# A change to a kernel

A Trainium2 kernel in raw Bass. Each change is traced through the code before it is run; then its result is given, and at the end why.

## The inputs

From the reference program:

~~~python
D_MODEL = 1024
BATCH = 1
SEQ = 256
DEPTH = 2
MIX_WIDTH = D_MODEL
GDN_HEADS = 4
GDN_HEAD_DIM = 128
GDN_WIDTH = GDN_HEADS * GDN_HEAD_DIM
GDN_CONV = 4
GDN_CHUNK = 64
NSA_HEADS = 8
NSA_KV_HEADS = 2
NSA_HEAD_DIM = 64
NSA_WIDTH = NSA_HEADS * NSA_HEAD_DIM
NSA_KV_WIDTH = NSA_KV_HEADS * NSA_HEAD_DIM
CMP_LEN = 32
CMP_STRIDE = 16
CMP_HIDDEN = 2 * NSA_HEAD_DIM
SEL_BLOCK = 64
N_SELECT = 16
WINDOW = 512
Q_BLOCK = 128
ROPE_THETA = 500000.0
ROT_DIM = NSA_HEAD_DIM // 4
D_FF = 2816
N_ADA = 9
NORM_EPS = 1e-6
IN_SIZES = (3 * GDN_WIDTH, GDN_WIDTH, GDN_HEADS, GDN_HEADS,
            NSA_WIDTH, NSA_KV_WIDTH, NSA_KV_WIDTH, NSA_KV_WIDTH,
            NSA_KV_WIDTH, NSA_KV_WIDTH, NSA_KV_WIDTH, 3 * NSA_HEADS)
IN_WIDTH = sum(IN_SIZES)
N_MIXERS = 2
N_META = 16
BLOCK = 128
EPS = 1e-6
NEG_INF = -1e30
FOX_HEADS = 16
FOX_HEAD_DIM = D_MODEL // FOX_HEADS
FOX_IN = 3 * D_MODEL + FOX_HEADS
FOX_FORGET_BIAS = 2.0
HG_HEADS = 8
HG_KEY_DIM = 128
N_GROUPS = 4
TOP_K = 2
def setup_inputs(seed=0):
    out = dict(first_inputs(seed))
    for name, value in second_inputs(seed + 1).items():
        if name != "x":
            out[name + "_2"] = value
    return out
def setup_inputs(seed=0):
    import zlib
    import numpy as np
    out = dict(_drawn_inputs(seed))
    spreads = {}
    factors = {'norm_g': 2.789,
     'gdn_norm_g': 5.031,
     'cmp_pe_k': 4.696,
     'nsa_norm_g': 4.081,
     'fox_norm_2': 3.613,
     'fox_b_f_2': 2.75,
     'fox_q_norm_2': 4.021,
     'fox_k_norm_2': 7.068,
     'hg_norm_2': 3.996,
     'hg_b_f_2': 64.0,
     'hg_lb_logits_2': 2.976,
     'hg_o_norm_2': 14.468,
     'moe_b_grp_2': 23.765,
     'moe_b_rt_2': 16.221,
     'moe_norm_2': 6.003}
    for name, (base, spread) in spreads.items():
        noise = np.random.default_rng([zlib.crc32(name.encode()), seed]).standard_normal(out[name].shape)
        drawn = base * np.exp(spread * noise) if base else spread * noise
        out[name] = jnp.asarray(drawn.astype(out[name].dtype))
    for name, factor in factors.items():
        out[name] = (out[name] * factor).astype(out[name].dtype)
    return out
~~~

## The kernel

This version passes the check below. Parts that the changes do not touch are left out, as marked.

~~~python
import itertools
from contextlib import ExitStack
import numpy as np
import concourse.bass as bass
from concourse import mybir
P = 128
D = 1024
KC = D // P
T1 = 256
META = 16
T2 = T1 + META
DEPTH = 2
NADA = 9 * D // P
GH = 4
# ... lines 15 to 25 left out
RING = 8
# ... lines 27 to 40 left out
    at, out = 0, {}
# ... lines 42 to 48 left out
VEC, NVEC = layout([("c", KC), ("ada_b", DEPTH * NADA), ("norm_g", DEPTH * 3 * KC), ("final_g", KC),
# ... lines 50 to 62 left out
FFN_SHARE = {(0, 0): (ADA_FIRST, 16), (0, 1): (32, 16), (1, 0): (48, 16), (1, 1): (68, 4)}
MIX_FIRST = (24, 28)
MIX_ADA = ((1, 1, 2, 2, 1, 1), (1, 1, 1, 1, 0, 0))
MIX_ORDER = (8, 9, 10, 11, 12, 13, 0, 1, 2, 3, 4, 5, 6, 7)
def ada_share(l, i, step):
    first, n = FFN_SHARE[l, i]
# ... lines 69 to 74 left out
def mix_share(l, p):
    first = MIX_FIRST[l] + sum(MIX_ADA[l][:p])
# ... lines 77 to 84 left out
    for st in stages:
# ... lines 86 to 137 left out
def releases(plan):
    count = dict(up_done=0, y_done=0, ada_rows=0, ada_acc=0, proj_done=0, xu=0, xd=0)
    out = []
    for s in plan:
# ... lines 142 to 151 left out
        elif s[0] == "edown":
            name, n = "xd", 1
            count[name] += 2 if s[2:4] == (1, 0) else 0
        elif s[0] == "hgin":
            out.append(("proj_done", count["proj_done"] + HG_LAST[s[1]]))
            count["proj_done"] += HG_LAST[-1] if s[1] == 15 else 0
# ... lines 158 to 163 left out
        else:
            name, n = "proj_done", slab_jobs(s)
        count[name] += n
# ... lines 167 to 173 stand in the diff
    out = []
    if st[0] == "mix":
        out += [("nq", c, c // 2, c % 2 * P, "act") for c in range(4)]
        out += [("nk", 0, 2, 0, "act"), ("vc", 0, 2, P, "act")]
        for i, slab in ((1, 3), (2, 4)):
# ... lines 179 to 182 left out
        out += qkv(0, 6) + qkv(2, 7) + [("cmp", c, 8 + c, 0, "act") for c in range(2)]
        out += [("gc", 0, 9, 0, "dve"), ("gr", 0, 9, 0, "dve"), ("gr", 1, 9, 0, "dve")]
        out += qkv(4, 10) + [("ct", 0, 10, 0, "act")] + qkv(6, 11) + [("cw", 0, 11, 0, "act")]
# ... lines 186 to 193 stand in the diff
            out += [("fv", (g, t), 3 * g + 2, 0, "act") for t in range(3)]
        out += [("half", c, 12 + c // 2, c % 2 * P, "dve") for c in range(KC)]
        out += [("out", c, 12 + c // 2, c % 2 * P, "dve") for c in range(KC)]
    elif st[0] == "hg":
        out += [("hq", c, c // 2, c % 2 * P, "act") for c in range(2 * KC)]
        value = lambda t: [("hv", (i, t), 8 + i, 0, "act") for i in range(4)]
        gate = lambda c0: [("hgate", c, 12 + c // 2, c % 2 * P, "act") for c in range(c0, c0 + 4)]
# ... lines 201 to 207 left out
    for st in stages:
# ... lines 209 to 215 left out
def x_written(stages):
    out, steps, jobs, dve_jobs, h = [("x_in", 32)], 0, 0, 0, 0
    for st in stages:
# ... lines 219 to 224 left out
        elif st[0] in ("mix", "fox", "hg"):
            dve_jobs += sum(j[4] == "dve" for j in stage_jobs(st))
            out.append(("proj_dve", dve_jobs))
# ... lines 228 to 344 left out
def build(nc, ap, stages, marks):
    plan = slab_plan(stages)
    free, arrive = releases(plan), arrivals(plan)
    with ExitStack() as ctx:
        sb = lambda name, shape, dt=F32: ctx.enter_context(nc.sbuf_tensor(name, shape, dt))
# ... lines 350 to 357 left out
        sq = sb("sq", [P, KC, T2])
# ... lines 359 to 365 left out
        ps = ctx.enter_context(nc.psum_tensor("ps", [P, 8, 512], F32))
        col = lambda name, i=0, n=1: vec[:, VEC[name][0] + i:VEC[name][0] + i + n]
        cst = lambda name, i=0, n=P: const[:, CONST[name][0] + i:CONST[name][0] + i + n]
        ident, ones, upper = cst("ident"), cst("ones"), cst("upper")
        eps = cst("eps", 0, 1)
        def view(at, *shape, whole=arena):
            n = int(np.prod(shape))
            v = whole[:, at:at + n]
            if len(shape) == 1:
                return v
            names = "abcd"[:len(shape)]
            return v.rearrange(f"p ({' '.join(names)}) -> p {' '.join(names)}", **dict(zip(names, shape)))
# ... lines 378 to 403 left out
        def _(sp):
            sp.dma_start(vec[:], ap["vec"]).then_inc(s["consts"], 16)
            sp.dma_start(const[:], ap["const"]).then_inc(s["consts"], 16)
            sp.dma_start(x[:, :, META:T2], ap["xT"].rearrange("p (k n) -> p k n", k=KC)).then_inc(s["x_in"], 16)
            sp.dma_start(x[:, :, 0:META], ap["metaT"].rearrange("p (k n) -> p k n", k=KC)).then_inc(s["x_in"], 16)
# ... lines 409 to 435 left out
            sp.dma_start(ap["outT"].rearrange("p (k n) -> p k n", k=KC), x[:, :, META:T2]).then_inc(s["out_done"], 16)
            sp.wait_ge(s["out_done"], 16)
        def stepper(engine, l=None, path="sparse"):
            eng = {"pe": nc.tensor, "act": nc.scalar, "dve": nc.vector}[engine]
            name = (lambda e: e + "_step") if l is None else (lambda e: f"{path}_{e}{l}")
            def mark(ins, *key):
                marks.put(name(engine), key)
                ins.then_inc(s[name(engine)], 1)
            def await_(other, *key):
                eng.wait_ge(s[name(other)], marks.value(name(other), key))
# ... lines 446 to 448 left out
        bank = lambda i, n=512: ps[:, i, 0:n]
        xs = lambda n: x[:, :, T2 - n:T2]
        QI, QO, ZS, NQK, VC, KC2, VT, SMALL = 0, 3108, 6180, 7204, 8996, 9252, 10276, 10788
# ... lines 452 to 455 left out
        VB, KBE, KD, DECT, LL, QE, TT, OT, NW, STATE, VN = (11300, 12324, 13348, 14372, 15396, 16420, 17444, 18468,
# ... lines 457 to 459 left out
        TT, OT, NW, STATE, VN = 11300, 12324, 13348, 13860, 7204
        ATT = DECT
# ... lines 462 to 486 left out
        before = lambda q, e: sum(j[4] == e for j in jobs[:job_at[q]])
# ... lines 488 to 554 left out
        def norm_of(st):
            if st[0] == "ffn" or st[0] == "mix":
                l, i = st[1], (1 if st[0] == "mix" else 2 * st[2])
                m = lambda j: (lambda k: mod[:, l, (3 * i + j) * KC + k:(3 * i + j) * KC + k + 1])
                return T1, m(1), m(0)
            name, at = {"final": ("final_g", 0), "fox": ("fox_g", 0), "hg": ("hg_g", 0)}.get(st[0], ("moe_g", None))
            at = KC * st[1] if at is None else at
            return (T1 if st[0] == "final" else T2), (lambda k: col(name, at + k)), None
        def gate_col(l, i, k):
            return mod[:, l, (3 * i + 2) * KC + k:(3 * i + 2) * KC + k + 1]
        def sum_slab(eng, steps, i, n):
# ... lines 566 to 568 left out
            wt = slab_view(i)
            for k in range(KC):
                if k == 0:
                    ins = nc.vector.tensor_scalar(acc[:, n % 4, :], wt[:, 0, :], cond[:, 0:1], None, ALU.mult)
                else:
                    ins = nc.vector.scalar_tensor_tensor(out=acc[:, n % 4, :], in0=wt[:, k, :], scalar=cond[:, k:k + 1],
# ... lines 575 to 581 left out
        def _(pe):
# ... lines 583 to 589 left out
            def run_jobs(q, st, lo, hi, slab, job, rhs=h, h_at=None, behind=False):
                n = T1 if st[0] == "mix" else T2
                seen = None
                for i, (kind, idx, sl, c0, _) in list(enumerate(stage_jobs(st)))[lo:hi]:
                    j = job + i
                    turns = 2 if kind in ("hv", "hgate", "fq", "fv") or (st[0], kind) == ("fox", "half") else 4
                    b = j % turns
                    if sl != seen:
                        if st[0] == "mix" and 3 <= sl < 6:
                            if sl == 3:
                                pe.wait_ge(s["ada_col"], shares_before(q))
# ... lines 601 to 607 stand in the diff
                        pe.wait_ge(s[job_read[j - back][0]], job_read[j - back][1])
                    wt = slab_view(nth_slab(st, slab, sl))
                    if kind == "cmp":
                        wt = slab_view(nth_slab(st, slab, sl), 16)
                        await_("dve", q, "kp", idx)
                        for i2 in range(16):
                            mm = nc.tensor.matmul(ps[0:32, b, 0:P], kp[:, idx, i2 // 8, i2 % 8], wt[:, i2, :], start=(i2 == 0), stop=(i2 == 15))
# ... lines 615 to 617 left out
                    elif (st[0], kind) == ("fox", "half"):
                        if idx == 0:
                            await_("act", q, "y_att", 3)
                        for k in range(4):
                            mm = nc.tensor.matmul(bank(b, n), wt[:, k, c0:c0 + P], rhs[:, k, 0:n], start=(k == 0),
                                                  stop=(k == 3))
                    elif st[0] == "hg" and kind in ("half", "out"):
                        span, o = ((0, HG_CUT), bank(4 + idx % 2, HG_CUT)) if kind == "half" else ((HG_CUT, T2), bank(b, P))
                        for k in range(KC):
                            if kind == "half" and i == lo and k == 0:
                                await_("dve", q, "y_hg", 0)
                            elif kind == "out" and i == lo and k % 4 == 0:
# ... lines 630 to 635 stand in the diff
                        if idx < 2:
                            await_("dve", q, "vb", idx)
                        for k in range(4, KC):
                            mm = nc.tensor.matmul(bank(4 + idx % 2, n), wt[:, k, c0:c0 + P], rhs[:, k, 0:n],
                                                  start=(k == 4), stop=(k == KC - 1))
                    elif kind in ("vtok", "gba", "fv", "hv"):
                        t = idx if kind == "gba" else idx[1]
                        at, size = (KT1 if st[0] == "mix" else KT2)[t]
                        width = {"vtok": P, "gba": 32}.get(kind, COLS)
                        if kind == "gba":
                            wt = ring[:, nth_slab(st, slab, sl) % RING, 0:KC * 32].rearrange("p (k n) -> p k n", k=KC)
                        for k in range(KC):
                            mm = nc.tensor.matmul(ps[0:size, b, 0:width], rhs[:, k, at:at + size],
                                                  wt[:, k, c0:c0 + width], start=(k == 0), stop=(k == KC - 1))
                    else:
                        ks = range(KC)
                        if kind == "out" and st[0] in ("mix", "fox"):
                            ks = range(4) if st[0] == "mix" else range(4, KC)
                        for k in ks:
                            if h_at and i == 0:
                                pe.wait_ge(s[h_at[0]], h_at[1] + k + 1)
                            mm = nc.tensor.matmul(bank(b, n), wt[:, k, c0:c0 + P], rhs[:, k, 0:n],
                                                  start=(k == ks[0]), stop=(k == ks[-1]))
                    mm.then_inc(s["proj_done"], 1)
                    if behind:
                        ss_behind(q + 1, idx)
            def pe_l2(q, l, idx, b):
                if idx % 2 == 0:
                    await_("act", q, "sq", idx // 2)
                for c in range(2):
                    mm = nc.tensor.matmul(ps[:, b, c * T1:(c + 1) * T1], ones, sq[:, 2 * idx + c, 0:T1], start=True, stop=True)
# ... lines 667 to 670 left out
            def pe_gr(q, l, t, b):
                for i in range(GH):
                    g1 = view(SMALL + 96, 8)[:, GH * t + i:GH * t + i + 1]
                    mm = nc.tensor.matmul(ps[:, b, i * P:(i + 1) * P], g1.to_broadcast([P, P]), upper, start=True, stop=True)
                return mm
            def pe_gk(q, l, t, b):
                await_("dve", q, "unitn", 3)
                for i in range(GH):
                    mm = nc.tensor.transpose(ps[:, b, i * P:(i + 1) * P], view(QO, 12, T1)[:, 4 + i, t * P:(t + 1) * P], ident)
                return mm
            def pe_kk(q, l, t, b):
                await_("dve", q, "unitn", 3)
                for i in range(GH):
# ... lines 684 to 691 left out
            def pe_cw(q, l, idx, b):
                hc = view(HC, 2, 32)
                await_("dve", q, "hc", 1)
                nc.tensor.matmul(ps[0:64, b, 0:32], col("w2k", l * 64, 64), hc[:, 0], start=True, stop=True)
                for e in range(2):
                    mm = nc.tensor.matmul(ps[0:NCMP, b, 64 + e * 64:128 + e * 64], hc[:, 1, e * 16:e * 16 + NCMP],
                                          col("w2v", l * 64, 64), start=True, stop=True)
                return mm
            def gdn_values(q):
                await_("act", q, "qkv", 2)
                for t in range(2):
                    for i in range(GH):
                        mm = nc.tensor.transpose(ps[:, 4 + t, i * P:(i + 1) * P],
# ... lines 705 to 710 stand in the diff
                uc, tc, pc = view(UC, 8, 32), view(TC, 8, 32), view(PC, 8, 32)
                eye = cst("near", 0, 32)
                def small(b, c, p):
                    return ps[c, b, 32 * p:32 * p + 32]
                for lev in range(5):
# ... lines 716 to 739 left out
                    if lev == 2:
                        turn_outputs(q, ("mix", l))
# ... lines 742 to 744 left out
                for p in range(8):
                    for c in (0, 64):
                        mm = nc.tensor.matmul(small(1, slice(c, c + 32), p), dd[c + 32:c + 64, p, c:c + 32],
# ... lines 748 to 750 left out
                for t in range(2):
                    for i in range(GH):
# ... lines 753 to 757 left out
                for p in range(8):
                    for c in (slice(0, 32), slice(64, 96)):
                        mm = nc.tensor.matmul(small(2, c, p), tc[c, p], pc[c, p], start=True, stop=True)
                mark(mm, q, "up", 5)
                for p in range(8):
                    mm = nc.tensor.matmul(small(3, slice(32, 64), p), pc[0:32, p], tc[0:32, p], start=True, stop=True)
# ... lines 764 to 778 left out
                nw, vn, st1, att, qe = view(NW, 4, P), hid_v, view(STATE, 4, P), view(ATT, 8, P), view(QE, 8, P)
                await_("dve", q, "u", 6)
                for i in range(GH):
                    mm = nc.tensor.matmul(ps[:, 1, i * P:(i + 1) * P], kbe[:, GH + i], uu[:, GH + i],
                                          start=True, stop=True)
                mark(mm, q, "w")
                for i in range(GH):
# ... lines 786 to 788 left out
                for i in range(GH):
# ... lines 790 to 793 left out
                await_("dve", q, "att", 0)
                for i in range(GH):
                    mm = nc.tensor.matmul(ps[:, 5, i * P:(i + 1) * P], vn[:, i], att[:, i], start=True, stop=True)
                mark(mm, q, "o", 0)
                await_("act", q, "nw")
                await_("act", q, "state")
                for i in range(GH):
# ... lines 801 to 817 stand in the diff
                    mm = nc.tensor.matmul(ps[:, 4 + j // 2, j % 2 * T1:j % 2 * T1 + T1], cst("rope"), nqk[:, j],
                                          start=True, stop=True)
                    if j % 2 or j == 6:
                        mark(mm, q, "rot", j // 2)
            def attention(q, st):
                units = attn_units(st)
                pb, pt = view(PB, 2, 2, T2), view(PT, 2, 2, 3 * P)
                def scores(n):
# ... lines 826 to 830 left out
                    if st[0] == "fox" and n % 6 == 0:
                        await_("dve", q, "fn", n // 6 * 4 + 3)
                    for e in range(2):
                        o = score_bank(st, n, e, keys)[0:qn]
                        fox = st[0] == "fox"
                        mm = nc.tensor.matmul(o, qt[64 * e:64 * e + 64, at:at + qn], kk[64 * e:64 * e + 64, 0:keys],
                                              start=True, stop=not fox)
                        if fox:
# ... lines 839 to 854 left out
                def values(n):
# ... lines 856 to 861 left out
                    if st[0] == "fox" and n % 6 == 0:
# ... lines 863 to 1054 left out
            def sparse_pe(q, l, slab):
# ... lines 1056 to 1058 left out
                def up_part(e, k):
# ... lines 1060 to 1065 left out
                    for c in range(4):
                        for hh in range(2):
                            wt = slab_view(slab + up_at(e, k, hh), 4)
# ... lines 1069 to 1078 left out
                def down_part(e):
# ... lines 1080 to 1082 left out
                    for hh in range(2):
                        if e:
                            slab_here(pe, slab + down_at(e, hh))
                            wt = slab_view(slab + down_at(e, hh), 2)
                        else:
                            pe.wait_ge(s["aside_in"], 32 * (l + 1))
                            wt = aside[hh]
# ... lines 1090 to 1094 left out
                        mm.then_inc(s["xd"], 1)
# ... lines 1096 to 1146 left out
            def dense_pe(q, l, slab):
                steps = 2 * NE
                mark2, await2 = stepper("pe", l, "dense")
                def up(k):
                    ex, hh = divmod(k, 2)
                    for f in range(2):
# ... lines 1153 to 1155 left out
                        for j, b in ((0, 0), (1, 2)):
                            for kk in range(2):
# ... lines 1158 to 1160 left out
                                wt = slab_view(i, 4)
# ... lines 1162 to 1169 left out
                def down(k):
                    ex, hh = divmod(k, 2)
                    i = slab + down_at(ex, hh)
                    wt = slab_view(i, 2) if ex else aside[hh]
# ... lines 1174 to 1178 left out
                    for d in range(KC):
# ... lines 1180 to 1184 left out
                        mm.then_inc(s[f"d_y{l}" if d < KC - 1 else "xd"], 1)
# ... lines 1186 to 1238 left out
            def ada_rows(i, n, b):
# ... lines 1240 to 1242 left out
                wt = slab_view(i)
# ... lines 1244 to 1300 left out
            for q, st in enumerate(stages):
# ... lines 1302 to 1318 left out
                n_ready += KC if st[0] == "mix" else 0
                if st[0] == "final":
                    continue
                if st[0] == "ffn":
                    n_ffn += 1
                    up_split(t, slab, n, first=(t == 0), h_at=KC * (n_ffn - 1))
# ... lines 1325 to 1336 left out
                elif st[0] == "mix":
                    job = job_at[q]
                    run_jobs(q, st, 0, 14, slab, job, h_at=("h_ready", n_ready - KC))
# ... lines 1340 to 1347 left out
                    run_jobs(q, st, 14, 16, slab, job)
                    await_("dve", q, "roped", 3)
                    scores(0)
                    for n_unit in range(n_units):
                        for i in MIX_STEPS[n_unit]:
                            run_jobs(q, st, i, i + 1, slab, job)
                        if n_unit == 15:
                            taken(pe, q, "cw", 0)
                        piece(n_unit)
# ... lines 1357 to 1364 stand in the diff
                    run_jobs(q, st, 0, 4, slab, job, h_at=("h_mul", n_mul - KC))
                    fox_logits(q)
                    for d in range(3):
                        run_jobs(q, st, 4 + d, 5 + d, slab, job)
# ... lines 1369 to 1371 left out
                    run_jobs(q, st, 7, 11, slab, job)
# ... lines 1373 to 1376 left out
                    for n_unit in range(n_units + 1):
                        piece(n_unit)
                        for what, i in fox_work(n_unit):
                            if what == "j":
                                run_jobs(q, st, i, i + 1, slab, job)
                            elif what == "h":
                                run_jobs(q, st, 28 + i, 29 + i, slab, job, rhs=view(FY, KC, T2))
# ... lines 1384 to 1390 left out
                    run_jobs(q, st, 36, 44, slab, job, rhs=view(FY, KC, T2), behind=True)
                    slab += 16
                elif st[0] == "hg":
                    job = job_at[q]
                    run_jobs(q, st, 0, 16, slab, job, h_at=("h_mul", n_mul - KC))
                    hg_scan(q, st, slab, job)
                    run_jobs(q, st, 44, 52, slab, job, behind=True)
# ... lines 1398 to 1402 left out
        def _(act):
# ... lines 1404 to 1419 left out
            def take(j):
                act.wait_ge(s["proj_done"], j + 1)
# ... lines 1422 to 1438 left out
            def mix_task(q, st, i):
# ... lines 1440 to 1443 left out
                if kind in ("qkv", "z"):
                    act.wait_ge(s["proj_done"], j + 1)
                    dst = view(QI, 12, T1 + 3)[:, idx, 3:] if kind == "qkv" else view(ZS, 4, T1)[:, idx]
                    nc.scalar.copy(dst, bank(b, T1)).then_inc(s["proj_act"], 1)
                elif kind == "cmp":
                    act.wait_ge(s["proj_done"], j + 1)
                    nc.scalar.copy(z30[0:32, idx], ps[0:32, b, 0:P]).then_inc(s["proj_act"], 1)
                elif kind == "ct":
                    act.wait_ge(s["proj_done"], j + 1)
                    mark(nc.scalar.activation(view(EC, 64), ps[:, b, 0:64], ACT.Exp, scale=-1.0), q, "ec")
                    nc.scalar.copy(view(ZC, 64), ps[:, b, 0:64]).then_inc(s["proj_act"], 1)
                elif kind == "cw":
                    act.wait_ge(s["proj_done"], j + 1)
# ... lines 1457 to 1459 left out
                elif kind == "gr":
                    act.wait_ge(s["proj_done"], j + 1)
                    mark(nc.scalar.activation(view(QE, 8, P)[:, 4 * idx:4 * idx + 4],
                                              ps[:, b, :].rearrange("p (a n) -> p a n", a=4), ACT.Exp), q, "eg", idx)
                elif kind == "l2":
                    act.wait_ge(s["proj_done"], j + 1)
# ... lines 1466 to 1470 left out
            def gdn_decays(q, t):
# ... lines 1472 to 1475 left out
                else:
                    mark(nc.scalar.activation(view(SMALL + 240, 8), view(SMALL + 224, 8), ACT.Exp), q, "ed")
                mark(nc.scalar.activation(dect[:, 4 * t:4 * t + 4], dect[:, 4 * t:4 * t + 4], ACT.Exp), q, "dect", t)
                mark(nc.scalar.activation(dd[:, 4 * t:4 * t + 4], dd[:, 4 * t:4 * t + 4], ACT.Exp, scale=-1.0), q, "dd", t)
            def gdn(q, l):
# ... lines 1481 to 1485 left out
                mark(nc.scalar.activation(view(ZS, 4, T1), view(ZS, 4, T1), ACT.Silu), q, "z")
                nc.scalar.preload_act_table_set("natural_log_exp_and_others")
                uu, uc, pc = view(UU, 8, P), view(UC, 8, 32), view(PC, 8, 32)
                for lev in range(1, 5):
# ... lines 1490 to 1495 left out
                    if lev == 2:
                        take_outputs(q, ("mix", l))
# ... lines 1498 to 1500 left out
                for c in (slice(0, 32), slice(64, 96)):
# ... lines 1502 to 1508 left out
                for c in (64, 0):
                    ins = nc.scalar.activation(uu[c:c + 32, :, c + 32:c + 64], eight(2, slice(c, c + 32)), ACT.Copy, scale=-1.0)
# ... lines 1511 to 1515 left out
                four = lambda b: ps[:, b, :].rearrange("p (a n) -> p a n", a=4)
                nw, vn, st1, ot = view(NW, 4, P), hid_v, view(STATE, 4, P), view(OT, 4, T1)
                await_("pe", q, "w")
                mark(nc.scalar.activation(nw, four(1), ACT.Copy, scale=-1.0), q, "nw")
                await_("pe", q, "vn", 0)
                mark(nc.scalar.copy(vn[:, 0:4], four(2)), q, "vn", 0)
# ... lines 1522 to 1540 stand in the diff
                act.wait_ge(s["proj_act"], act_before(q) + 6)
                for c, src in enumerate((nqk[:, 4], view(VC, T1))):
                    for g in range(2):
                        nc.scalar.copy(k2[0:64, c, g, :], src[64 * g:64 * g + 64, 0::2])
                        ins = nc.scalar.copy(k2[64:128, c, g, :], src[64 * g:64 * g + 64, 1::2])
                mark(ins, q, "kc2")
            def attention(q, st):
# ... lines 1548 to 1550 left out
                scale = 0.125 if st[0] == "mix" else 1.0
                def exp(n):
# ... lines 1553 to 1556 left out
                    for e in range(2):
                        ins = nc.scalar.activation(pb[0:qn, n % 2, e, 0:keys], pb[0:qn, n % 2, e, 0:keys], ACT.Exp,
                                                   bias=stat[0:qn, n % 4, 1, e:e + 1], scale=scale,
# ... lines 1560 to 1579 left out
            def nsa_root(q):
                for i in range(2):
                    r8 = nsa_rms[:, 8 * i:8 * i + 8]
                    await_("dve", q, "oss", i)
                    mark(nc.scalar.activation(r8, r8, ACT.Ln, scale=1.0 / 64, bias=eps), q, "orms0", i)
# ... lines 1585 to 1592 left out
            def square(q, d):
                act.wait_ge(s["proj_dve"], dve_before(q) + d + 1)
# ... lines 1595 to 1597 left out
            def root(q, d):
                await_("pe", q, "fss", d)
                mark(nc.scalar.activation(sq[:, d % 8, :], bank(7, T2), ACT.Ln, scale=1.0 / FOXD, bias=eps), q, "fln", d)
                await_("act", q, "fln", d)
                mark(nc.scalar.activation(sq[:, d % 8, :], sq[:, d % 8, :], ACT.Exp, scale=-0.5), q, "frn", d)
            def value_in(q, job, i):
                idx = stage_jobs(("fox",))[i][1]
                act.wait_ge(s["proj_done"], job + i + 1)
# ... lines 1606 to 1625 left out
            def hg_act(q, job, st):
# ... lines 1627 to 1630 left out
                def take(i):
                    kind, idx, _, _, _ = stage_jobs(st)[i]
                    act.wait_ge(s["proj_done"], job + i + 1)
# ... lines 1634 to 1720 left out
                for p in range(2):
                    await_("pe", q, "hon", 1 + p)
                    v = sq[:, 4 * p:4 * p + 4, HG_CUT:T2]
                    mark(nc.scalar.activation(v, ps[:, p, :].rearrange("p (a n) -> p a n", a=4), ACT.Ln, scale=1.0 / P,
                                              bias=eps), q, "hon0", 3 + p)
# ... lines 1726 to 1734 left out
            def sparse_act(q, l):
# ... lines 1736 to 1748 left out
                def take_y(e):
                    act.wait_ge(s["xd"], 2 * NE * l + 2 * e + 2)
# ... lines 1751 to 1782 left out
            def dense_act(q, l):
                steps = 2 * NE
                mark2, await2 = stepper("act", l, "dense")
                def gates(e):
                    w(f"gb_ps{l}", e + 1, 4)
                    nc.scalar.copy(view(GBC, 2, T2)[:, e % 2], bank(6, T2)).then_inc(s[f"gb_ready{l}"], 1)
                def step(k):
# ... lines 1790 to 1793 left out
                    for f in range(2):
# ... lines 1795 to 1801 left out
                        nc.scalar.activation(sil[:, f, 0:T2], bank(f, T2), ACT.Silu).then_inc(s[f"d_silu{l}"], 1)
# ... lines 1803 to 1822 left out
            def norm_root(q, n_norm, n):
# ... lines 1824 to 1831 left out
                nc.scalar.activation(rstd[:, 0:n], rstd[:, 0:n], ACT.Exp, scale=-0.5).then_inc(s["rstd_ready"], 1)
# ... lines 1833 to 1845 left out
            nc.scalar.activation(cond[:], col("c", 0, KC), ACT.Silu).then_inc(s["cond_ready"], 1)
# ... lines 1847 to 1850 left out
            for q, st in enumerate(stages):
# ... lines 1852 to 1860 left out
                n, scale, shift = norm_of(st)
# ... lines 1862 to 1886 left out
                elif st[0] == "mix":
                    job = job_at[q]
                    qi, zs, nqk = view(QI, 12, T1 + 3), view(ZS, 4, T1), view(NQK, 7, T1)
                    def evict(i):
# ... lines 1891 to 1893 left out
                        act.wait_ge(s["proj_done"], job + i + 1)
                        dst = {"qkv": lambda: qi[:, idx, 3:], "nq": lambda: nqk[:, idx], "z": lambda: zs[:, idx],
                               "nk": lambda: nqk[:, 4 + idx], "vc": lambda: view(VC, T1)}[kind]()
                        nc.scalar.copy(dst, bank((job + i) % 4, T1)).then_inc(s["proj_act"], 1)
# ... lines 1898 to 1902 left out
                    mark(nc.scalar.activation(view(SMALL + 128, 2, 28), view(SMALL, 2, 32)[:, :, 0:28], ACT.Exp,
                                              scale=-1.0), q, "sg")
# ... lines 1905 to 1954 left out
                elif st[0] == "hg":
# ... lines 1956 to 1959 left out
        def _(dve):
# ... lines 1961 to 1973 left out
            def conv(q, l, c):
                qi, qo = view(QI, 12, T1 + 3), view(QO, 12, T1)
                for tap in range(4):
                    tapw = col("conv", (4 * l + tap) * 12 + c)
# ... lines 1978 to 1993 left out
                mark(nc.vector.reciprocal(ec, ec), q, "ecr", c)
                await_("dve", q, "ecr", c)
                mark(nc.vector.tensor_tensor(view(HC, 2, 32)[:, c], zc, ec, ALU.mult), q, "hc", c)
# ... lines 1997 to 2003 stand in the diff
                                                             op0=ALU.mult, op1=ALU.add)
                    else:
                        ins = nc.vector.tensor_tensor(xd, src, xd, ALU.add)
                    ins.then_inc(s["proj_dve"], 1)
            def gdn_gates(q, l):
                ba, u8, sp, na = view(SMALL, 2, 32), view(SMALL + 184, 2, 4), view(SMALL + 192, 2, 4), view(SMALL + 204, 2, 4)
                dtb = col("dt", l * GH, GH).rearrange("p (a n) -> p a n", a=1).to_broadcast([P, 2, GH])
# ... lines 2011 to 2017 left out
                eab = view(SMALL + 200, 4).rearrange("p (a n) -> p a n", a=1).to_broadcast([P, 2, GH])
                mark(nc.vector.scalar_tensor_tensor(out=view(SMALL + 96, 2, 4), in0=sp, scalar=-1.0, in1=eab,
                                                    op0=ALU.mult, op1=ALU.mult), q, "g")
            def block_keys(q, l):
                await_("act", q, "kc2")
                for c, name in enumerate(("pek", "pev")):
                    for half in range(2):
                        pe8 = col(name, l * 16 + 8 * half, 8).rearrange("p (a b n) -> p a b n", a=1, b=1)
# ... lines 2026 to 2029 left out
            def gdn_decays(q, t, b):
# ... lines 2031 to 2034 left out
                for i in range(GH):
                    p = GH * t + i
# ... lines 2037 to 2040 left out
                nc.vector.tensor_tensor(gl[:, 4 * t:4 * t + 4], last, gc[:, 4 * t:4 * t + 4], ALU.subtract)\
                    .then_inc(s["proj_dve"], 1)
            def gdn_unit(q, b):
                await_("act", q, "rn", b)
                r, v = sq[:, 2 * b:2 * b + 2, 0:T1], view(QO, 12, T1)[:, 2 * b:2 * b + 2]
# ... lines 2046 to 2053 left out
            def gdn_keys(q, t, j):
# ... lines 2055 to 2064 left out
                dve.wait_ge(s["proj_done"], j + 1)
                nc.vector.tensor_tensor(view(KD, 8, P)[:, s4], src, along(SMALL + 240, t), ALU.mult)
                nc.vector.tensor_tensor(view(KBE, 8, P)[:, s4], src, along(SMALL + 256, t), ALU.mult)\
                    .then_inc(s["proj_dve"], 1)
# ... lines 2069 to 2073 left out
            def gdn_lower(q, t, j):
                dd = view(LL, 8, P)
                dve.wait_ge(s["proj_done"], j + 1)
# ... lines 2077 to 2082 left out
                ins.then_inc(s["proj_dve"], 1)
            def mix_task(q, st, i):
# ... lines 2085 to 2091 left out
                elif kind == "gc":
                    dve.wait_ge(s["proj_done"], j + 1)
                    nc.vector.tensor_copy(view(SMALL + 216, 8), ps[:, j % 4, 0:8]).then_inc(s["proj_dve"], 1)
# ... lines 2095 to 2108 left out
            def y_half(q, st, job, lo, hi):
                for c in range(lo, hi):
                    dve.wait_ge(s["proj_done"], job + 45 + c + 1)
                    xd = x[:, c, T2 - T1:T2]
                    nc.vector.scalar_tensor_tensor(out=xd, in0=bank(4 + c % 2, T1), scalar=gate_col(st[1], 1, c), in1=xd,
                                                   op0=ALU.mult, op1=ALU.add).then_inc(s["proj_dve"], 1)
            def gdn(q, l, job):
# ... lines 2116 to 2118 left out
                four = lambda b: ps[:, b, :].rearrange("p (a n) -> p a n", a=4)
# ... lines 2120 to 2177 left out
                for t in range(2):
                    s4 = slice(4 * t, 4 * t + 4)
                    await_("act", q, "dect", t)
                    mark(nc.vector.tensor_tensor(dect[:, s4], dect[:, s4], up4, ALU.mult), q, "dect", t)
                for t in range(2):
                    s4 = slice(4 * t, 4 * t + 4)
# ... lines 2184 to 2186 left out
                att = view(ATT, 8, P)
                for t in range(2):
                    s4 = slice(4 * t, 4 * t + 4)
                    await_("pe", q, "qk", t)
# ... lines 2191 to 2201 stand in the diff
                    m = 2 if b < 3 else 1
                    two = lambda t: t.rearrange("p (a n) -> p a n", a=1).to_broadcast([P, m, T1])
                    v = nqk[:, 2 * b:2 * b + m]
# ... lines 2205 to 2212 left out
            def attention(q, st):
                units = attn_units(st)
                pb, stat = view(PB, 2, 2, T2), view(STAT, 4, 3, 2)
                scale = 0.125 if st[0] == "mix" else 1.0
                fox = st[0] == "fox"
                oacc = view(OACC, 3, KC * P) if fox else nsa_out
                def softmax_max(n):
# ... lines 2220 to 2231 left out
                    if fox:
# ... lines 2233 to 2295 left out
            def fox_in(q, job, d):
                i = job + fox_job(d)
                dve.wait_ge(s["proj_done"], i + 1)
                nc.vector.tensor_copy(fox_chunk(d), bank(i % 2, T2)).then_inc(s["proj_dve"], 1)
            def fox_half(q, job, c):
                i = job + 28 + c
                dve.wait_ge(s["proj_done"], i + 1)
                nc.vector.tensor_tensor(x[:, c], bank(i % 2, T2), x[:, c], ALU.add).then_inc(s["proj_dve"], 1)
# ... lines 2304 to 2340 left out
            def hg_dve(q, job):
                def half_add(c):
                    dve.wait_ge(s["proj_done"], job + 36 + c + 1)
                    nc.vector.tensor_tensor(x[:, c, 0:HG_CUT], bank(4 + c % 2, HG_CUT), x[:, c, 0:HG_CUT], ALU.add)\
                        .then_inc(s["proj_dve"], 1)
# ... lines 2346 to 2528 left out
            def sparse_dve(q, l):
# ... lines 2530 to 2538 left out
                def take_turn(e):
                    await2("pe", "turn", e)
                    if e >= 2:
                        dve.wait_ge(s["xd"], 2 * NE * l + 2 * (e - 1))
# ... lines 2543 to 2584 left out
                mark(nc.vector.tensor_reduce(index, cand, X_AXIS, ALU.max), q, name + "idx")
                await_("dve", q, name + "idx")
                mark(nc.vector.tensor_tensor(onehot, rev, wide(index), ALU.is_equal), q, name + "oh")
            def route(q, l):
                lg, goh, el = view(LG, 3, 36), view(GOH, 3, GROUPS), view(EL, 3, PER_GROUP)
                top1, top2, el2 = view(TOP1, 3, PER_GROUP), view(TOP2, 3, PER_GROUP), view(EL2, 3, PER_GROUP)
                bias = col("moe_b", 36 * l, 36).rearrange("p (a n) -> p a n", a=1).to_broadcast([P, 3, 36])
# ... lines 2592 to 2621 left out
            def dense_dve(q, l):
# ... lines 2623 to 2641 left out
                def dense_add(k):
                    for d in range(KC):
# ... lines 2644 to 2649 left out
                        nc.vector.tensor_tensor(x[:, d], bank(4 + d % 2, T2), x[:, d], ALU.add).then_inc(s["moe_x"], 1)
# ... lines 2651 to 2702 left out
            def split_lo(i):
                dve.wait_ge(s["w_hi"], split_at[i] + 1)
                wt = slab_view(i)
# ... lines 2706 to 2726 left out
            def y_add(t, n, gate):
                for d in range(KC):
                    if d % 2 == 0:
                        dve.wait_ge(s["y_done"], KC * t + d + 2)
                    xd = x[:, d, T2 - n:T2]
# ... lines 2732 to 2734 left out
            def rope_tables():
                pos = arena[:, 0:T1].bitcast(I32)
                ang, turns, whole, r = (arena[:, T1 * i:T1 * (i + 1)] for i in range(1, 5))
# ... lines 2738 to 2760 left out
            for q, st in enumerate(stages):
# ... lines 2762 to 2766 left out
                n, scale, shift = norm_of(st)
# ... lines 2768 to 2812 left out
                elif st[0] in ("mix", "fox", "hg"):
                    job = job_at[q]
                    if st[0] == "mix":
                        l = st[1]
                        mark(nc.vector.memset(view(QI, 12, T1 + 3)[:, :, 0:3], 0.0), q, "pad")
                        for p in range(6):
                            for i, (kind, idx, sl, _, eng) in enumerate(stage_jobs(st)[:14]):
                                if eng == "dve" and sl == p:
                                    dve.wait_ge(s["proj_done"], job + i + 1)
# ... lines 2822 to 2826 left out
                                    ins.then_inc(s["proj_dve"], 1)
# ... lines 2828 to 2856 left out
                    elif st[0] == "hg":
                        hg_dve(q, job)
                    else:
                        mark(nc.vector.tensor_scalar(view(STAT + 40, 1), col("qg"), 0.125, None, ALU.mult), q, "qg")
# ... lines 2861 to 2875 left out
                        for n_unit in range(n_units):
# ... lines 2877 to 2880 left out
                            for what, i in fox_work(n_unit):
                                if what == "j" and stage_jobs(st)[i][0] == "fq":
                                    fox_in(q, job, i // 7 * 4 + i % 7)
                                elif what == "s":
                                    fox_norm(q, i)
                                elif what == "h":
# ... lines 2887 to 2893 stand in the diff
def kernel(**inputs):
    import concourse.bacc as bacc
    from concourse.bass_utils import run_bass_kernel_spmd
# ... lines 2897 to 2909 left out
~~~

## The check

Each version is built for the chip and then run in the instruction-level simulator with its race detector on. The run must end, and the outputs must be finite and agree with the reference within bounds. A version can fail by a data race, a semaphore race, a deadlock, NaN or inf, wrong values, a read of memory that it has not written, or a refusal by the build. The simulator fills memory that was never written with NaN and refuses most reads of bytes that still belong to an earlier tile.

## Change 1, to the kernel above

~~~diff
--- before.py
+++ after.py
@@ -167,7 +167,7 @@
         out.append((name, count[name]))
     return out
 def slab_jobs(s):
-    return {"mixin": (2, 2, 3, 3, 2, 2, 6, 6, 2, 2, 2, 3, 3, 2), "cmpw": (1, 4), "mixout": (10, 2, 2, 2), "foxout": (10, 2, 2, 2), "hgout": (10, 2, 2, 2),
+    return {"mixin": (2, 2, 3, 3, 2, 2, 6, 6, 2, 2, 2, 3, 3, 2), "cmpw": (1, 4), "mixout": (18, 2, 2, 2), "foxout": (10, 2, 2, 2), "hgout": (10, 2, 2, 2),
             "foxin": (2,) * 8 + (3,) * 4,
             "hgin": (2,) * 8 + (3,) * 4 + (2,) * 4}.get(s[0], (2,) * 4)[s[-2]]
 def stage_jobs(st):
@@ -186,8 +186,7 @@
         out += qkv(8, 12) + qkv(10, 13)
         out += [("l2", 0, 14, 0, "act"), ("l2", 1, 14, 0, "act"), z(0), ("l2", 2, 14, 0, "act"), ("l2", 3, 14, 0, "act"), z(1)]
         out += [z(2), ("gk", 0, 15, 0, "dve"), ("gk", 1, 15, 0, "dve"), z(3), ("kk", 0, 15, 0, "dve"), ("kk", 1, 15, 0, "dve")]
-        out += [("half", c, 16 + c // 2, c % 2 * P, "dve") for c in range(KC)]
-        out += [("out", c, 16 + c // 2, c % 2 * P, "dve") for c in range(KC)]
+        out += [(kind, c, 16 + c // 2, c % 2 * P, "dve") for kind in ("half", "first", "out") for c in range(KC)]
     elif st[0] == "fox":
         for g in range(4):
             out += [("fq", KC * part + 2 * g + c, 3 * g + part, c * P, "dve") for part in range(2) for c in range(2)]
@@ -601,7 +600,7 @@
                             mix_cols(q, st, sl - 3 and sum(MIX_ADA[st[1]][:sl - 2]), sum(MIX_ADA[st[1]][:sl - 1]))
                         slab_here(pe, nth_slab(st, slab, sl))
                         seen = sl
-                    back = 2 if kind == "half" else turns
+                    back = 2 if kind == "half" or (st[0], kind) == ("mix", "first") else turns
                     if (st[0], kind) == ("fox", "out") and idx == 0:
                         back = 1
                     if j >= back:
@@ -630,6 +629,13 @@
                                 await_("dve", q, "y_hg", 1 + k // 4)
                             mm = nc.tensor.matmul(o, wt[:, k, c0:c0 + P], rhs[:, k, span[0]:span[1]], start=(k == 0),
                                                   stop=(k == KC - 1))
+                    elif st[0] == "mix" and kind in ("first", "out"):
+                        at, o = (0, ps[:, (7, 5)[idx % 2], 0:P]) if kind == "first" else (P, bank(b, P))
+                        if idx == 0:
+                            await_("dve", q, "y_gdn", at // P)
+                            await_("dve", q, "att", 1)
+                        for k in range(4):
+                            mm = nc.tensor.matmul(o, wt[:, k, c0:c0 + P], rhs[:, k, at:at + P], start=(k == 0), stop=(k == 3))
                     elif kind == "half":
                         if idx == 0:
                             await_("act", q, "y_att", 1)
@@ -705,6 +711,12 @@
                                                  view(QO, 12, T1)[:, 8 + i, t * P:(t + 1) * P], ident)
                     mark(mm, q, "vtok", t)
             def gdn(q, l, st, slab, job):
+                def root_sums(t):
+                    await_("act", q, "osq", t)
+                    for c in range(GH):
+                        mm = nc.tensor.matmul(ps[:, t, c * P:(c + 1) * P], ones, sq[:, c, t * P:(t + 1) * P], start=True,
+                                              stop=True)
+                    mark(mm, q, "on", t)
                 qo = view(QO, 12, T1)
                 half = lambda a, b: run_jobs(q, st, 45 + a, 45 + b, slab, job)
                 dd, tri, uu = view(LL, 8, P), view(TT, 8, P), view(UU, 8, P)
@@ -801,17 +813,16 @@
                     nc.tensor.matmul(ps[:, 3, i * P:(i + 1) * P], uu[:, GH + i], vb[:, GH + i], start=True, stop=False)
                     mm = nc.tensor.matmul(ps[:, 3, i * P:(i + 1) * P], nw[:, i], st1[:, i], start=False, stop=True)
                 mark(mm, q, "vn", 1)
+                root_sums(0)
                 await_("act", q, "vn", 1)
                 await_("dve", q, "att", 1)
                 for i in range(GH):
                     nc.tensor.matmul(ps[:, 6, i * P:(i + 1) * P], vn[:, GH + i], att[:, GH + i], start=True, stop=False)
                     mm = nc.tensor.matmul(ps[:, 6, i * P:(i + 1) * P], st1[:, i], qe[:, GH + i], start=False, stop=True)
                 mark(mm, q, "o", 1)
-                await_("act", q, "osq")
-                for c in range(GH):
-                    mm = nc.tensor.matmul(ps[:, c // 2, c % 2 * T1:c % 2 * T1 + T1], ones, sq[:, c, 0:T1],
-                                          start=True, stop=True)
-                mark(mm, q, "on")
+                run_jobs(q, st, 53, 56, slab, job)
+                root_sums(1)
+                run_jobs(q, st, 56, 61, slab, job)
             def nsa_rope(q, l):
                 nqk = view(NQK, 7, T1)
                 for j in range(7):
@@ -1357,8 +1368,7 @@
                     piece(n_units)
                     await_("dve", q, "o", n_units - 1)
                     gdn(q, st[1], st, slab, job)
-                    await_("dve", q, "y_gdn")
-                    run_jobs(q, st, 53, 61, slab, job, behind=True)
+                    run_jobs(q, st, 61, 69, slab, job, behind=True)
                     slab += 20
                 elif st[0] == "fox":
                     job = job_at[q]
@@ -1522,19 +1532,21 @@
                 await_("pe", q, "state")
                 mark(nc.scalar.copy(st1, four(4)), q, "state")
                 await_("pe", q, "o", 0)
+                mark(nc.scalar.activation(sq[:, 0:4, 0:P], four(5), ACT.Square), q, "osq", 0)
                 mark(nc.scalar.copy(ot[:, :, 0:P], four(5)), q, "ot", 0)
                 await_("pe", q, "vn", 1)
                 mark(nc.scalar.copy(vn[:, 4:8], four(3)), q, "vn", 1)
+                def root(t):
+                    v = sq[:, 0:4, t * P:(t + 1) * P]
+                    await_("pe", q, "on", t)
+                    mark(nc.scalar.activation(v, four(t), ACT.Ln, scale=1.0 / P, bias=eps), q, "on0", t)
+                    await_("act", q, "on0", t)
+                    mark(nc.scalar.activation(v, v, ACT.Exp, scale=-0.5), q, "on", t)
+                root(0)
                 await_("pe", q, "o", 1)
+                mark(nc.scalar.activation(sq[:, 0:4, P:T1], four(6), ACT.Square), q, "osq", 1)
                 mark(nc.scalar.copy(ot[:, :, P:T1], four(6)), q, "ot", 1)
-                await_("act", q, "ot", 1)
-                mark(nc.scalar.activation(sq[:, 0:4, 0:T1], ot, ACT.Square), q, "osq")
-                await_("pe", q, "on")
-                for b in range(2):
-                    mark(nc.scalar.activation(sq[:, 2 * b:2 * b + 2, 0:T1], ps[:, b, :].rearrange("p (a n) -> p a n", a=2),
-                                              ACT.Ln, scale=1.0 / P, bias=eps), q, "on0", b)
-                await_("act", q, "on0", 1)
-                mark(nc.scalar.activation(sq[:, 0:4, 0:T1], sq[:, 0:4, 0:T1], ACT.Exp, scale=-0.5), q, "on")
+                root(1)
             def nsa_blocks(q, l, job):
                 nqk = view(NQK, 7, T1)
                 await_("dve", q, "roped", 2)
@@ -1997,7 +2009,7 @@
             def y_out(q, st, job, first, n):
                 for c in range(KC):
                     dve.wait_ge(s["proj_done"], job + first + c + 1)
-                    n = P if st[0] == "hg" else n
+                    n = P if st[0] in ("hg", "mix") else n
                     src, xd = bank((job + first + c) % 4, n), x[:, c, T2 - n:T2]
                     if st[0] == "mix":
                         ins = nc.vector.scalar_tensor_tensor(out=xd, in0=src, scalar=gate_col(st[1], 1, c), in1=xd,
@@ -2191,11 +2203,20 @@
                     await_("dve", q, "dect", t)
                     mark(nc.vector.tensor_tensor(att[:, s4], dect[:, s4], four(6 + t), ALU.mult), q, "att", t)
                 ot = view(OT, 4, T1)
-                await_("act", q, "on")
-                mark(nc.vector.scalar_tensor_tensor(out=ot, in0=ot, scalar=col("gdn_g", l), in1=sq[:, 0:4, 0:T1],
-                                                    op0=ALU.mult, op1=ALU.mult), q, "on")
-                await_("dve", q, "on")
-                mark(nc.vector.tensor_tensor(h[:, 0:4, 0:T1], ot, view(ZS, 4, T1), ALU.mult), q, "y_gdn")
+                for t in range(2):
+                    ts = slice(t * P, (t + 1) * P)
+                    await_("act", q, "on", t)
+                    await_("act", q, "ot", t)
+                    mark(nc.vector.scalar_tensor_tensor(out=ot[:, :, ts], in0=ot[:, :, ts], scalar=col("gdn_g", l),
+                                                        in1=sq[:, 0:4, ts], op0=ALU.mult, op1=ALU.mult), q, "on", t)
+                    await_("dve", q, "on", t)
+                    mark(nc.vector.tensor_tensor(h[:, 0:4, ts], ot[:, :, ts], view(ZS, 4, T1)[:, :, ts], ALU.mult),
+                         q, "y_gdn", t)
+                    for c in {0: range(3), 1: range(3, KC)}[t]:
+                        dve.wait_ge(s["proj_done"], job + 53 + c + 1)
+                        xd = x[:, c, META:META + P]
+                        nc.vector.scalar_tensor_tensor(out=xd, in0=ps[:, (7, 5)[c % 2], 0:P], scalar=gate_col(l, 1, c), in1=xd,
+                                                       op0=ALU.mult, op1=ALU.add).then_inc(s["proj_dve"], 1)
             def nsa_rope(q, l):
                 nqk, tmp = view(NQK, 7, T1), view(RTMP, 2, T1)
                 for b in range(4):
@@ -2887,7 +2908,7 @@
                                     fox_half(q, job, i)
                         output(n_units - 1)
                         fox_half(q, job, 7)
-                    first = {"mix": 53, "fox": 36, "hg": 44}[st[0]]
+                    first = {"mix": 61, "fox": 36, "hg": 44}[st[0]]
                     for i in split_seq(q + 1, stages[q + 1])[0:2]:
                         split_lo(i)
                     y_out(q, st, job, first, n)
~~~

### Trace

1. The hunks in order.
 - `slab_jobs`: first mixout slab 10 → 18.
 - `stage_jobs`: eight `first` jobs are inserted (relative 53–60); `out` moves to 61–68.
 - `run_jobs`: `back` = 2 for mix `first`; a new branch uses banks 7/5 for `first` and `bank(b, P)` for `out`.
 - PE `gdn`: `root_sums(t)` writes bank t; `first` jobs run inside gdn.
 - PE main: the `y_gdn` wait is removed and `out` runs as 61–69.
 - ACT: `osq`, `on0` and `on` are split per half; `Square` now reads banks 5/6.
 - `y_out`: width P for mix.
 - DVE `gdn`: norm, gate product and the `first` additions run per half.
 - DVE main: base 61.

2. Job counts. The mixin tuple sums to 2+2+3+3+2+2+6+6+2+2+2+3+3+2 = 40, and cmpw adds 5, giving 45. Halves are 45–52, firsts 53–60, outs 61–68. The first mixout slab is last read by `out` 0 and 1, the 8+8+2 = 18th job after 45, so 18 is right. The later slabs add 2 each, ending at 69. The earlier constants 53 and 61 match. The shift of 8 leaves every j % 4 and j % 2 of later stages unchanged.

3. Algebra of the split. `first` covers h columns 0:128 for k 0–3 and adds into `x[:, c, META:META + P]`, columns 16–143. `out` covers h columns 128:256 and adds into `x[:, c, T2 - n:T2]` with n = 128, columns 144–271. Halves supply k 4–7 over all 256 columns. Every product is added exactly once, with the same gate. `job + first + c` with 61 gives the same bank as `b = j % 4` on the PE.

4. Does bank 7 still hold data when `first` 0 writes it? Its prior content is the `qk` 1 product read by `four(6 + t)` at t = 1. The branch waits `await_("dve", q, "att", 1)`, which is marked on that read.

5. Does bank 5 hold live data when `first` 1 writes it? It held half 7, then `o` 0. ACT now reads `o` 0 twice, in `osq` 0 and `ot` 0. `root_sums(0)` waits only for `osq` 0, which would not cover the copy. The PE then waits `await_("act", q, "vn", 1)`, and ACT marks `vn` 1 after `ot` 0 on the same step semaphore; ACT is strict FIFO. Both reads are covered.

6. Recycling inside `first`. Job 55 (idx 2, bank 7) waits for job 53's read; job 56 (bank 5) for job 54's; job 60 (bank 5) for job 58's. Job 53 waits for half 6's read and job 54 for half 7's. `out` 0 (job 61, back 4) waits for job 57. Its own bank lies in 0–3, so it does not need job 60's read.

7. Banks 0–3 under `root_sums` and `out`. `root_sums(1)` overwrites bank 1, last holding `w`; the PE already awaited ACT `nw`. `root_sums(0)` overwrites bank 0 earlier than before. No printed instruction from `w` on uses bank 0: w is 1, vn 2 and 3, state 4, o 5 and 6, qk 6 and 7. Earlier level results precede DVE `u` 6 and ACT `nw`, both awaited. Lines 786–793 are partly left out. `out` 0 waits `y_gdn` 1, hence ACT `on` 1, so banks 0 and 1 have been read; banks 2 and 3 were read by the two `vn` copies earlier on ACT.

8. Bank starts. Each `root_sums` product is one start/stop matmul on its own 128 columns, 4 × 128 fp32 = 2 KiB, one bank. The `first` groups run k = 0..3 uninterrupted, so no open group loses its written-bits. `four(t)` is [P, 4, 128], matching `sq[:, 0:4, t * P:(t + 1) * P]`.

9. SBUF hazards on `sq`. The `Ln` overwrites the squares only after PE `on` t, so the ones-matmul has read them. `Exp` waits for `on0` t. DVE reads after ACT `on` t. Do old readers of `sq` remain at `osq` 0? The l2 values feed the unit norm, which precedes the keys and `u` 6; PE `o` 0 follows that, and ACT waits `o` 0.

10. Hazards on `ot`. OT at 12324 overlays the attention buffers `pb` and `pt`. PE reads them in attention, before `o` 0, so the unchanged copy is safe. DVE waits both `on` t and `ot` t, then its own `on` t before the second product. ACT's write of the upper half and DVE's update of the lower half are disjoint. `ZS` silu was marked earlier on ACT than `on` 0.

11. Same-engine x hazard: does `first` c read x before y_half c has landed? The Trainium skill's Vector engine page says the drain does not make a same-engine read-after-write safe, so an order is needed. PE job 53 waits for the proj_dve count through half 6 and job 54 for half 7, and DVE then waits proj_done of that job. Thus `first` c follows y_half c for every c: c = 0 and 6 by half 6's count or later, c = 7 by far. `out` touches columns written only by y_half, also ordered.

12. Are all y_half additions issued before the new DVE block, keeping proj_dve in job order? Banks 4 and 5 hold halves and are reused by state and `o` 0; PE issues `o` 0 after `att` 0. The y_half calls are in left-out lines, but they likely come before `att`.

13. Deadlock walk. PE: vn 1, wait osq 0, on 0, wait vn 1, o 1. ACT: osq 0, ot 0, vn 1, root(0) needing on 0, then osq 1, ot 1. DVE: on 0, y_gdn 0, waits jobs 53–55. PE issues exactly 53–55, then `root_sums(1)`. ACT root(1) proceeds; PE job 56 needs read 54 and job 57 needs read 55, both within `range(3)`. Job 58 needs read 56, which DVE does after y_gdn 1, which needs PE on 1, already issued before 56. The cycle never closes.

14. h writes. DVE writes `h[:, 0:4, P:T1]` while PE reads `h[:, k, 0:P]`: disjoint columns. `out` 0 awaits `y_gdn` 1.

15. Slabs and the next stage. The four mixout slabs already stayed from half to out, so ring pressure is unchanged. `x_written` counts DVE jobs from `stage_jobs`, so it grows by 8. Per-chunk waits of the trailing norm and `ss_behind` are left out; any wait on the last eight additions follows all `first` additions.

16. Operands: Square from PSUM to SBUF on ACT is legal and sits in every table set; the DVE additions have one PSUM tensor input. The names used, `job`, `slab` and `st` on the PE and `job` on DVE, are in scope in their gdn functions.

17. No fault follows from the printed lines. The riskiest new access is `first` 1 into bank 5 after two ACT reads, closed by `await_("act", q, "vn", 1)`. The remaining risk sits in left-out counts. The forecast is a pass.

Verdict before the run: it passes the check (chance of passing: 87 in 100).

### Result

The version passed the check. It also gave the right result on a Trainium2 chip.

## Why change 1 passed

A near version failed with a data race:

~~~text
PsumBankConflict: PSUM bank conflict (core 0): DVE READ(ps) and the earlier PE WRITE(ps) both use PSUM bank 2, partitions 0-31, and nothing orders them: the earlier instruction is PE instruction #2829 and engine DVE is only synchronized with PE instructions through #2821.
Prior Instruction I-4452 :  PE Matmult out=[dt.float32@ps_set+1024:[[4096, 128], [1, 128]]] in=[dt.float32@h_set+944:[[2176, 128], [1, 128]], dt.float32@ring_set+2944:[[16384, 128], [1, 128]]] start_tensor_calc=False stop_tensor_calc=True tile_size=(128, 128) tile_position=(0, 0)  update:S[proj_done]++1
[cut]
~~~

From that version to this one:

~~~diff
--- before.py
+++ after.py
@@ -631,5 +631,5 @@
                                                   stop=(k == KC - 1))
                     elif st[0] == "mix" and kind in ("first", "out"):
-                        at, o = (0, ps[:, (7, 2)[idx % 2], 0:P]) if kind == "first" else (P, bank(b, P))
+                        at, o = (0, ps[:, (7, 5)[idx % 2], 0:P]) if kind == "first" else (P, bank(b, P))
                         if idx == 0:
                             await_("dve", q, "y_gdn", at // P)
@@ -2216,5 +2216,5 @@
                         dve.wait_ge(s["proj_done"], job + 53 + c + 1)
                         xd = x[:, c, META:META + P]
-                        nc.vector.scalar_tensor_tensor(out=xd, in0=ps[:, (7, 2)[c % 2], 0:P], scalar=gate_col(l, 1, c), in1=xd,
+                        nc.vector.scalar_tensor_tensor(out=xd, in0=ps[:, (7, 5)[c % 2], 0:P], scalar=gate_col(l, 1, c), in1=xd,
                                                        op0=ALU.mult, op1=ALU.add).then_inc(s["proj_dve"], 1)
             def nsa_rope(q, l):
~~~

The easiest place to break is the bank of the `first` products once the `out` products start. `first` waits for the read two jobs back and `out` for the read four jobs back: `back = 2 if kind == "half" or (st[0], kind) == ("mix", "first") else turns`. So `out` 1, relative job 62, waits only for the read of job 58, not for that of job 60, `first` 7.

The line that keeps this right is `ps[:, (7, 5)[idx % 2], 0:P]`. `out` writes `bank(b, P)` with b = j % 4, banks 0 to 3, and neither 7 nor 5 is among them.

The near version used `(7, 2)`, which put `first` 7 in bank 2. Its message names a PE write at `ps_set+1024`, which is 2 × 512, bank 2. The input `h_set+944` is 3 × 272 + 128: k = 3, at = 128, so an `out` job's last matmul. The unordered DVE read is likely that of `first` 7. Instruction 2829 lies 8 after 2821, the length of two `out` jobs of 4 matmuls.

The rule comes from the message, and the Trainium skill's PSUM page agrees: two engines on one bank and quadrant must be ordered. Bank 5's earlier contents are covered by `await_("act", q, "vn", 1)`. The near version on a chip: not run.

The trace in hindsight. The forecast was right. Step 6 decided it: job 61 waits for job 57, and "Its own bank lies in 0–3, so it does not need job 60's read". This is exactly what the near version lost. Step 5 closes the other side of bank 5, and the last step ranks that entry as riskiest, although the near failure came at the exit.

Step 16 says Square "sits in every table set". The Trainium skill's ScalarE page names relu, copy, identity and abs for every set, not Square; the removed `osq` line already used Square there.

Step 12 rested on left-out `y_half` calls, step 9 partly on left-out readers of `sq`, step 7 on lines 786–793, and step 15 on left-out norm waits. The pass settles those doubts for the simulator, and the chip's right result shows no harm there.

To carry over. When new PSUM jobs with a shorter reuse distance are put in front of jobs that rotate through other banks, check that the later jobs' wait reaches the last read of every bank they overwrite, or that the two bank sets are disjoint.
